# A change to a kernel

A Trainium2 kernel in raw Bass. Each change is traced through the code before it is run; then its result is given, and at the end why.

## The inputs

From the reference program:

~~~python
D_MODEL = 1024
BATCH = 1
SEQ = 512
DEPTH = 1
MEM_LEN = 256
HEAD_DIM = 64
A_HEADS = 8
A_KV_HEADS = 2
A_HALF_WIN = 128
B_HEADS = 8
B_BRANCHES = ((128, 1), (512, 4), (2048, 16))
MIX_WIDTH = (A_HEADS + B_HEADS) * HEAD_DIM
IN_SIZES = (A_HEADS * HEAD_DIM, A_KV_HEADS * HEAD_DIM, A_KV_HEADS * HEAD_DIM,
            B_HEADS * HEAD_DIM, B_HEADS * HEAD_DIM, B_HEADS * HEAD_DIM)
N_BUCKETS = 32
MAX_DISTANCE = 1024
X_HEADS = 4
X_HEAD_DIM = D_MODEL // X_HEADS
N_GROUPS = 4
EXPERTS_PER_GROUP = 8
TOP_K = 2
D_EXPERT = 512
ALPHA = (2.0 * DEPTH) ** 0.25
BETA = (8.0 * DEPTH) ** -0.25
LN_EPS = 1e-5
NEG = -1e30
kernel_name = "hybrid_dilated_window_moe_encoder"
~~~

The reference program's inputs, by name, type and shape:

~~~text
x: float32 [1, 512, 1024]
mem: float32 [1, 256, 1024]
ln_in_g: float32 [1024]
ln_in_b: float32 [1024]
w_in: float32 [1, 1024, 2304]
rel_bias: float32 [32, 16]
sink_a: float32 [1, 8]
norm_a_g: float32 [1, 512]
norm_b_g: float32 [1, 512]
w_out: float32 [1, 1024, 1024]
ln1_g: float32 [1, 1024]
ln1_b: float32 [1, 1024]
xq: float32 [1, 1024, 1024]
xkv: float32 [1, 1024, 2048]
xo: float32 [1, 1024, 1024]
ln2_g: float32 [1, 1024]
ln2_b: float32 [1, 1024]
w_group: float32 [1, 1024, 4]
b_group: float32 [1, 4]
w_router: float32 [1, 1024, 32]
b_router: float32 [1, 32]
w_gate: float32 [1, 4, 8, 1024, 512]
w_up: float32 [1, 4, 8, 1024, 512]
w_down: float32 [1, 4, 8, 512, 1024]
ln3_g: float32 [1, 1024]
ln3_b: float32 [1, 1024]
~~~

## The kernel

This version passes the check below. Parts that the changes do not touch are left out, as marked.

~~~python
from contextlib import ExitStack
import concourse.bass as bass
from concourse import mybir
F32 = mybir.dt.float32
F32R = mybir.dt.float32r
BF16 = mybir.dt.bfloat16
I32 = mybir.dt.int32
U32 = mybir.dt.uint32
ALU = mybir.AluOpType
ACT = mybir.ActivationFunctionType
AX = mybir.AxisListType.X
P = 128
D = 1024
KC = D // P
SEQ = 512
NT = SEQ // P
MEM = 256
MT = MEM // P
HD = 64
XH, XD = 4, 256
NG, EG = 4, 8
NE = NG * EG
FE = 512
FC = FE // P
NR = NG + NE
ALPHA = 2.0 ** 0.25
EPS = 1e-5
BIG = 1e30
HALF = 64
UNIT = 4096
LEVELS = SEQ // P
COLS = (LEVELS + 1) * NE
OOB = 4096
TZW = 896
TZ0 = 384
PLAN = [("memT", 4, "BB", None), ("xk", 8, "AD", None), ("bias", 2, "DD", None), ("xv", 2, "AD", None),
# ... lines 37 to 48 left out
def job_of(name, i):
    return JOBS[name][i]
def evacs(engine, job):
    return sum(letter in (engine, "B") for letter in EVAC[:job + 1])
SLABS = ["xk0", "xk1", "xv0", "xv1", "qa", "kava", "qb", "kb", "vb", "wo0", "wo1", "xq0", "xq1", "xo0", "xo1"]
LAST = dict(xk0=job_of("xk", 3), xk1=job_of("xk", 7), xv0=job_of("xv", 1), xv1=job_of("xv", 3), qa=job_of("qa", 3),
            kava=job_of("va", 0), qb=job_of("qb", 3), kb=job_of("kb", 3), vb=job_of("vb", 3), wo0=job_of("mix", 3),
            wo1=job_of("mix", 7), xq0=job_of("xq", 3), xq1=job_of("xq", 7), xo0=job_of("xo", 3), xo1=job_of("xo", 7))
STAGES = 3
PIECES = 4
POOL_SLABS = ["xv1", "xq0", "xo1"]
PAIRS = [("A", j) for j in range(4)] + [("B", j) for j in range(4)]
def head_of(pair, hb):
    group, j = PAIRS[pair]
    return 2 * j + hb + (8 if group == "B" else 0)
def keys_of(pair, tile):
    if PAIRS[pair][0] == "B":
        return list(range(NT))
    return [k for k in (tile - 1, tile, tile + 1) if 0 <= k < NT]
def build(nc, x, mem, ln_in_g, ln_in_b, w_in, rel_bias, sink_a, norm_a_g, norm_b_g, w_out, ln1_g, ln1_b,
          xq, xkv, xo, ln2_g, ln2_b, w_group, b_group, w_router, b_router, w_gate, w_up, w_down,
          ln3_g, ln3_b, bucket_onehot, band_mask, out):
    y_dram = nc.dram_tensor("y_dram", (2 * SEQ, D), F32, kind="Internal").ap()
    bias_dram = nc.dram_tensor("bias_dram", (16, 1024), F32, kind="Internal").ap()
# ... lines 73 to 81 left out
    with ExitStack() as ctx:
        def sb(name, shape, dt=F32):
            return ctx.enter_context(nc.sbuf_tensor(name, shape, dt))
        def sem(name):
            return ctx.enter_context(nc.semaphore(name))
        PS = ctx.enter_context(nc.psum_tensor("PS", [P, 8, 512], F32))
# ... lines 88 to 90 left out
        Q = sb("Q", [P, 9216])
        def parts(name, start, floats):
            return nc.alloc_sbuf_tensor_at(name, [P, floats], F32R, offset=arena + 4 * start, align_bytes=32)
# ... lines 94 to 104 left out
        H = sb("H", [P, NT, D])
        aT_hi = parts("aT_hi", 6 * UNIT, 4096)[:, :].rearrange("p (k s) -> p k s", k=KC)
        h2T = R2[:, :].rearrange("p (k s) -> p k s", k=KC)
        Y = R2[:, :].rearrange("p (t f) -> p t f", t=NT)
# ... lines 109 to 121 left out
        XKV = sb("XKV", [P, 4096])
        xkT = XKV[:, 0:2048].rearrange("p (k s) -> p k s", k=KC)
        xv = XKV[:, 2048:4096].rearrange("p (t f) -> p t f", t=MT)
        lnG = sb("lnG", [P, D])
        kaT = lambda g: Q[:, 2048:2560] if g == 0 else lnG[:, 0:512]
        lnB = sb("lnB", [P, D])
        XW = sb("XW", [P, 3072])
        toep_a = lambda s: XW[:, s * 3 * P:(s + 1) * 3 * P]
        onehot = XW[0:32, 0:1024]
        maskrow = XW[0:16, 1024:2048]
        biasrow = XW[0:16, 2048:3072]
        xprob = lambda h: (XW[:, 0:1024] if h % 2 == 0 else lnG[:, :]).rearrange("p (t m) -> p t m", t=NT)
        xprobT = XW[:, 1024:3072].rearrange("p (b m s) -> p b m s", b=2, m=MT)
        ident = sb("ident", [P, P])
# ... lines 136 to 153 left out
        rest = Q[:, 6144:7168]
        xg = lambda s: lnG[:, 0:512] if s else Q[:, 6656:7168]
        silu = lnB[:, :].rearrange("p (b f) -> p b f", b=2)
        yrow = lambda u: Q[:, 4608 + 1024 * u:5632 + 1024 * u]
        xgT = lambda u: Q[:, 1024 * u:1024 + 1024 * u].rearrange("p (k s) -> p k s", k=KC)
# ... lines 159 to 186 left out
        before = sb("before", [P, P], BF16)
# ... lines 188 to 194 left out
        x_in = [sem(f"x_in{t}") for t in range(NT)]
        lng_in = [sem(f"lng_in{i}") for i in range(4)]
        slab_in = [sem(f"slab_in{i}") for i in range(STAGES)]
        first_in = [sem(f"first_in{c}") for c in range(PIECES)]
# ... lines 199 to 210 left out
        pair_ok, pair_turned = map(sem, ["pair_ok", "pair_turned"])
        sinkd_ok, sinke_ok, y_ok = map(sem, ["sinkd_ok", "sinke_ok", "y_ok"])
        ssq_ok, rms_ok, yn_ok = map(sem, ["ssq_ok", "rms_ok", "yn_ok"])
        xs_done, xm_done, xe_done, xp_done, xt_done = map(sem, ["xs_done", "xm_done", "xe_done", "xp_done", "xt_done"])
        xpt_act, xpt_dve, xpv_done, xo_act, xo_dve = map(sem, ["xpt_act", "xpt_dve", "xpv_done", "xo_act", "xo_dve"])
        dve_chain, pool_chain, act_chain = map(sem, ["dve_chain", "pool_chain", "act_chain"])
        out_done = sem("out_done")
        router_in = sem("router_in")
        gate_in = [sem(f"gate_in{u}") for u in range(2)]
        gate_w2_in = sem("gate_w2_in")
        up_in = [sem(f"up_in{u}") for u in range(2)]
        down_in = [sem(f"down_in{u}") for u in range(2)]
        part_ok, rest_ok = map(sem, ["part_ok", "rest_ok"])
        parts_act = sem("parts_act")
        logits_done, gexp_in, gexp_ok, chosen_ok, pos_done, table_ok = map(
            sem, ["logits_done", "gexp_in", "gexp_ok", "chosen_ok", "pos_done", "table_ok"])
        pick_ok, idxmm_done, idx_ok, sidx_ok = map(sem, ["pick_ok", "idxmm_done", "idx_ok", "sidx_ok"])
        row_out = [sem(f"row_out{u}") for u in range(2)]
        ht_done, hidt_ok = map(sem, ["ht_done", "hidt_ok"])
        gu_done, silu_ok, hid_ok, down_done, ya_ok, yd_ok, rows_done, rows_ok, xt2_done, xgt_ok = (
            [sem(f"{name}{s}") for s in range(2)]
            for name in ("gu_done", "silu_ok", "hid_ok", "down_done", "ya_ok", "yd_ok", "rows_done", "rows_ok",
                         "xt2_done", "xgt_ok"))
        dve_loop, alpha_ok, comb_ok, comb_used, pool_turn, gatew_ok, weighed_ok = map(
            sem, ["dve_loop", "alpha_ok", "comb_ok", "comb_used", "pool_turn", "gatew_ok", "weighed_ok"])
        gain_ok, scaled_ok, shift_ok = map(sem, ["gain_ok", "scaled_ok", "shift_ok"])
        comb_in = [[sem(f"comb_in{r}_{t}") for t in range(NT)] for r in range(2)]
        block = ctx.enter_context(nc.Block())
        def waits_evac(eng, job):
            eng.wait_ge(evac_act, evacs("A", job))
            eng.wait_ge(evac_dve, evacs("D", job))
        def first_pair(p):
            return isinstance(p, int) and p == 0
        def from_halves(s):
            return PS[:, 2 + s, :].rearrange("p (c b s) -> p c b s", c=4, b=2)
        def col_of(p, u):
            return slice(2 * p + u, 2 * p + u + 1) if isinstance(p, int) else bass.ds(p * 2 + u, 1)
        def flipped(ap):
            return ap.rearrange("p (t s) -> p t s", s=P)[:, :, ::-1]
        def tiles(ap):
            return ap.rearrange("p (t s) -> p t s", s=P)
        def piece(ap, s, c):
            n = KC // PIECES
            return ap[:, n * c:n * c + n, 0:256 if s == "kava" else 512]
        def landings(s):
            i = SLABS.index(s)
            return 16 * (i // STAGES + (i % STAGES > 0))
        def lo_written(eng, name, pieces=PIECES):
            mine = [x for x in SLABS if (x in POOL_SLABS) == (name in POOL_SLABS)]
            eng.wait_ge(lo_pool if name in POOL_SLABS else lo_dve, PIECES * mine.index(name) + pieces)
        def half_tile(ap, i, backwards=False):
            t, half = (i % 4, i // 4) if backwards else (i // 2, i % 2)
            ap = ap[:, 4 * half:4 * half + 4, P * t:P * t + P]
            return ap[:, :, ::-1] if backwards else ap
        @block.sync
        def _(sp):
            for t in range(MT):
                sp.dma_start(memR[:, t, :], mem[0, P * t:P * t + P, :]).then_inc(mem_in[t], 16)
            def load_slab(s):
                i = SLABS.index(s)
                if i >= STAGES:
                    sp.wait_ge(job_done, LAST[SLABS[i - STAGES]] + 1)
                if s == "xq0":
                    sp.wait_ge(pv_done, 32)
                if s == "kava":
                    sp.dma_start(slab(s)[:, :, 0:256], slab_src[s]).then_inc(slab_in[i % STAGES], 16)
                elif i == 0:
                    for c in range(PIECES):
                        sp.dma_start(piece(slab(s), s, c), piece(slab_src[s], s, c)).then_inc(first_in[c], 16)
                else:
                    sp.dma_start(slab(s), slab_src[s]).then_inc(slab_in[i % STAGES], 16)
            load_slab("xk0")
            load_slab("xk1")
            for t in range(NT):
                sp.dma_start(H[:, t, :], x[0, P * t:P * t + P, :]).then_inc(x_in[t], 16)
            sp.dma_start(lnG[:, :], ln_in_g.rearrange("(a f) -> a f", a=1).partition_broadcast(P)).then_inc(lng_in[0], 16)
            sp.dma_start(lnB[:, :], ln_in_b.rearrange("(a f) -> a f", a=1).partition_broadcast(P)).then_inc(lng_in[0], 16)
            load_slab("xv0")
            load_slab("xv1")
            load_slab("qa")
            sp.wait_ge(evac_dve, evacs("D", job_of("bias", 1)))
            sp.dma_start(bias_dram, biasrow).then_inc(bias_out, 16)
            sp.wait_ge(bias_out, 16)
            sp.dma_start(XW[:, :].rearrange("p (h w) -> p h w", h=8),
                         bass.AP(bias_dram.tensor, 1 + TZ0 - P, [[1, P], [1024, 8], [1, 3 * P]])).then_inc(toep_a_in, 16)
            sp.dma_start(nsink[:, :], sink_a.partition_broadcast(P)).then_inc(small_in, 16)
            for s in SLABS[5:11]:
                load_slab(s)
                if s == "kava":
                    for g, gain in enumerate((norm_a_g, norm_b_g)):
                        sp.dma_start(gains[:, 4 * g:4 * g + 4], gain[0].rearrange("(k p) -> p k", p=P),
                                     allow_slow_non_contiguous=True).then_inc(gain_in, 16)
            sp.wait_ge(job_done, job_of("vb", 3) + 1)
            for q in range(8):
                if q >= 4:
                    sp.wait_ge(l_done, 8 * (4 + q // 2 - 1))
                src = bass.AP(bias_dram.tensor, (8 + q) * 1024 + 1, [[1, P], [1, TZW]])
                sp.dma_start(toep_b(q % 4), src).then_inc(toep_b_in[q % 4], 16)
            for s in SLABS[11:15]:
                load_slab(s)
            sp.wait_ge(job_done, LAST["xq1"] + 1)
            sp.dma_start(gate_w(0), gate_src[0]).then_inc(gate_in[0], 16)
            sp.wait_ge(job_done, LAST["xo0"] + 1)
            sp.dma_start(up_w(0), up_src[0]).then_inc(up_in[0], 16)
            sp.dma_start(up_w(1), up_src[1]).then_inc(up_in[1], 16)
            sp.wait_ge(job_done, LAST["xo1"] + 1)
            sp.dma_start(down_w(0), down_src[0]).then_inc(down_in[0], 16)
            sp.dma_start(gate_w(1), gate_src[1]).then_inc(gate_in[1], 16)
            sp.dma_start(down_w(1), down_src[1]).then_inc(down_in[1], 16)
            sp.wait_ge(logits_done, NT)
            sp.dma_start(gate_w2, gate_src[2]).then_inc(gate_w2_in, 16)
            def load_pair(pair, expert):
                for u in range(2):
                    for s in range(2):
                        sp.wait_ge(gu_done[s], pair * 2 + (u - 1))
                    if not (isinstance(pair, int) and (pair, u) == (1, 0)):
                        sp.dma_start(gate_w(u), gate_src[bass.ds(expert + u, 1)].rearrange("a p k n -> p (a k) n")).then_inc(gate_in[u], 16)
                    sp.dma_start(up_w(u), up_src[bass.ds(expert + u, 1)].rearrange("a p k n -> p (a k) n")).then_inc(up_in[u], 16)
                    for s in range(2):
                        sp.wait_ge(down_done[s], pair * 2 + (u - 1))
                    sp.dma_start(down_w(u), down_src[bass.ds(expert + u, 1)].rearrange("a p k n -> p (a k) n")).then_inc(down_in[u], 16)
            load_pair(1, 2)
            with sp.Fori(2, NE // 2) as p:
                load_pair(p, p * 2)
            sp.wait_ge(table_ok, 1)
            pairs = sp.value_load(n_pairs, min_val=NE // 2, max_val=NE // 2 * LEVELS)
            with sp.If(pairs > NE // 2):
                with sp.Fori(NE // 2, pairs, NE // 2) as base:
                    with sp.Fori(0, NE // 2) as p:
                        load_pair(base + p, p * 2)
            for u in range(2):
                sp.wait_ge(row_out[u], pairs * 16)
            y_src = y_dram.rearrange("(r t p) f -> t p r f", r=2, p=P)
            for t in range(NT):
                for r in range(2):
                    sp.dma_start(comb[:, t, r], y_src[t, :, r]).then_inc(comb_in[r][t], 16)
                if t < 2:
                    sp.dma_start((lnG, lnB)[t][:, :], (ln3_g, ln3_b)[t].partition_broadcast(P)).then_inc(lng_in[3], 16)
            for t in range(NT):
                if t < 2:
                    sp.wait_ge(shift_ok, t + 1)
                else:
                    sp.wait_ge(h_ok, 3 * NT + t - 1)
                sp.dma_start(out[0, P * t:P * t + P, :], H[:, t, :]).then_inc(out_done, 16)
            sp.wait_ge(out_done, 16 * NT)
        @block.gpsimd
        def _(pool):
            chain = [0]
            def link(ins):
                chain[0] += 1
                ins.then_inc(pool_chain, 1)
                pool.wait_ge(pool_chain, chain[0])
            link(nc.gpsimd.memset(ident[:, :], 0.0))
            nc.gpsimd.affine_select(out=ident[:, :], in_=ident[:, :], compare_op=ALU.not_equal, fill=1.0, base=0,
                                    pattern=[[-1, P]], channel_multiplier=1).then_inc(ident_ok, 1)
            nc.gpsimd.memset(half_neg[:, :], -0.5)
            nc.gpsimd.iota(iota_e[:, :], [[1, NE]], base=0, channel_multiplier=0, allow_small_or_imprecise_dtypes=True)
            nc.gpsimd.iota(iota_s[:, :], [[1, P]], base=0, channel_multiplier=0, allow_small_or_imprecise_dtypes=True)
            nc.gpsimd.memset(numbers[:, :, 0:1], 1.0)
            nc.gpsimd.iota(numbers[:, :, 1:2], [[0, NT]], base=0, channel_multiplier=1, allow_small_or_imprecise_dtypes=True)
            nc.gpsimd.iota(numbers[:, :, 2:3], [[1, NT]], base=0, channel_multiplier=0, allow_small_or_imprecise_dtypes=True)
            link(nc.gpsimd.memset(ones[:, :], 1.0))
            nc.gpsimd.affine_select(out=before[:, :], in_=ones[:, :], compare_op=ALU.is_gt, fill=0.0, base=0,
                                    pattern=[[1, P]], channel_multiplier=-1).then_inc(consts_ok, 1)
            pool.wait_ge(consts_ok, 1)
            def layer_rstd(n):
                t = n % NT
                pool.wait_ge(var_ok, n + 1)
                link(nc.gpsimd.tensor_scalar(rstd[:, t:t + 1], meanvar[:, t, 1:2], EPS, None, ALU.add))
                nc.gpsimd.tensor_tensor(rstd[:, t:t + 1], rstd[:, t:t + 1], half_neg[:, 0:1], ALU.pow).then_inc(rstd_ok, 1)
            def split_lo(name, pieces=range(PIECES)):
                i = SLABS.index(name)
                for c in pieces:
                    pool.wait_ge(hi_ok, PIECES * i + c + 1)
                    nc.gpsimd.tensor_tensor(piece(slab_lo(i), name, c), piece(slab(name), name, c),
                                            piece(slab_hi(i), name, c).bitcast(F32), ALU.subtract).then_inc(lo_pool, 1)
            for n in range(NT):
                layer_rstd(n)
            split_lo("xv1")
            for g in range(2):
                pool.wait_ge(ssq_ok, NT * (g + 1))
                part = slice(NT * g, NT * g + NT)
                link(nc.gpsimd.tensor_scalar(rms[:, part], ssq[:, part], 1.0 / 512, EPS, ALU.mult, ALU.add))
                nc.gpsimd.tensor_tensor(rms[:, part], rms[:, part], half_neg[:, part], ALU.pow).then_inc(rms_ok, 1)
            def h2_parts(t):
                pool.wait_ge(parts_act, 2 * t + 1)
                nc.gpsimd.tensor_tensor(rest, H[:, t, :], h2_part(0)[:, t, :], ALU.subtract).then_inc(rest_ok, 1)
                pool.wait_ge(rest_ok, t + 1)
                pool.wait_ge(parts_act, 2 * t + 2)
                nc.gpsimd.tensor_tensor(h2_part(2)[:, t, :], rest, h2_part(1)[:, t, :], ALU.subtract).then_inc(part_ok, 1)
                pool.wait_ge(part_ok, t + 1)
            split_lo("xq0", range(0, 2))
            layer_rstd(NT)
            split_lo("xq0", range(2, PIECES))
            for n in range(NT + 1, 2 * NT):
                layer_rstd(n)
            split_lo("xo1")
            for t in range(NT):
                if t >= 2:
                    h2_parts(t - 2)
                layer_rstd(2 * NT + t)
            h2_parts(2)
            h2_parts(3)
            def scatter(u, rows):
                pool.indirect_dma_start(y_dram, bass.IndirectOffsetOnAxis(sidx[0:rows, u:u + 1], 0), yrow(u)[0:rows], None,
                                        bounds_check=2 * SEQ - 1, oob_is_err=False).then_inc(row_out[u], 16)
            pool.wait_ge(table_ok, 1)
            pairs = pool.value_load(n_pairs, min_val=NE // 2, max_val=NE // 2 * LEVELS)
            nc.gpsimd.tensor_scalar(H[:, :, :].rearrange("p t f -> p (t f)"), H[:, :, :].rearrange("p t f -> p (t f)"),
                                    ALPHA, None, ALU.mult).then_inc(alpha_ok, 1)
            def visits(p):
                for u in range(2):
                    now = pool.value_load(countJ[:, col_of(p, u)], min_val=0, max_val=SEQ)
                    pool.wait_ge(sidx_ok, p * 2 + (u + 1))
                    for s in range(2):
                        pool.wait_ge(ya_ok[s], p * 2 + (u + 1))
                        pool.wait_ge(yd_ok[s], p * 2 + (u + 1))
                    pool.sem_inc(pool_turn, 1)
                    with pool.If(now > HALF):
                        scatter(u, P)
                    with pool.Else():
                        scatter(u, HALF)
            visits(0)
            with pool.Fori(1, pairs) as p:
                visits(p)
            pool.sem_inc(pool_turn, 1)
            def first_output(t):
                pool.wait_ge(weighed_ok, t - 1)
                nc.gpsimd.tensor_tensor(H[:, t, :], H[:, t, :], comb[:, t, 0, :], ALU.add).then_inc(comb_ok, 1)
            def shift(t):
                pool.wait_ge(scaled_ok, t + 1)
                nc.gpsimd.tensor_tensor(H[:, t, :], H[:, t, :], lnB[:, :], ALU.add).then_inc(shift_ok, 1)
            pool.wait_ge(alpha_ok, 1)
            pool.wait_ge(lng_in[3], 32)
            layer_rstd(3 * NT)
            shift(0)
            first_output(2)
            layer_rstd(3 * NT + 1)
            first_output(3)
            shift(1)
            layer_rstd(3 * NT + 2)
            layer_rstd(3 * NT + 3)
        @block.scalar
        def _(act):
            act.dma_start(relb[:, :], rel_bias).then_inc(table_in, 16)
            act.dma_start(onehot, bucket_onehot).then_inc(table_in, 16)
            act.dma_start(maskrow, band_mask).then_inc(table_in, 16)
            def load_norm(i, g, b):
                act.wait_ge(h_ok, NT * i)
                act.dma_start(lnG[:, :], g.partition_broadcast(P)).then_inc(lng_in[i], 16)
                act.dma_start(lnB[:, :], b.partition_broadcast(P)).then_inc(lng_in[i], 16)
            def job_copy(job, dst, src, scale=1.0):
                act.wait_ge(job_done, job + 1)
                nc.scalar.activation(dst, src, ACT.Copy, scale=scale).then_inc(evac_act, 1)
            def my_jobs(name):
                return [i for i, job in enumerate(JOBS[name]) if EVAC[job] == "A"]
            def split_hi(name):
                i = SLABS.index(name)
                if i:
                    act.wait_ge(slab_in[i % STAGES], landings(name))
                if i >= 2:
                    act.wait_ge(job_done, LAST[SLABS[i - 2]] + 1)
                for c in range(PIECES):
                    if i == 0:
                        act.wait_ge(first_in[c], 16)
                    if name in ("wo0", "wo1"):
                        for k in range(2 * c, 2 * c + 2):
                            last = nc.scalar.activation(slab_hi(i)[:, k, :], slab(name)[:, k, :], ACT.Copy,
                                                        scale=gains[:, k:k + 1])
                    else:
                        last = nc.scalar.activation(piece(slab_hi(i), name, c), piece(slab(name), name, c), ACT.Copy)
                    last.then_inc(hi_ok, 1)
            def tile_hi(name, i, dst, backwards=False):
                job = job_of(name, i)
                act.wait_ge(job_done, job + 1)
                nc.scalar.activation(half_tile(dst, i, backwards), PS[:, BANK[job], :].rearrange("p (c s) -> p c s", c=4),
                                     ACT.Copy).then_inc(evac_act, 1)
            for i in range(4):
                tile_hi("memT", i, memT_hi)
            split_hi("xk0")
            for i in my_jobs("xk"):
                job_copy(job_of("xk", i), xkT[:, i, :], PS[:, BANK[job_of("xk", i)], 0:MEM])
                if i % 4 == 0:
                    split_hi(("xk1", "xv0")[i // 4])
            split_hi("xv1")
            for i in my_jobs("xv"):
                job_copy(job_of("xv", i), xv[:, i % 2, 512 * (i // 2):512 * (i // 2) + 512], PS[:, BANK[job_of("xv", i)], :])
                for j in range(2 * i, 2 * i + 4):
                    tile_hi("hT", j, aT_hi)
                if i == 0:
                    split_hi("qa")
            for i in my_jobs("qa"):
                job_copy(job_of("qa", i), flipped(qaT[:, i, :]), tiles(PS[:, BANK[job_of("qa", i)], :]), -HD ** -0.5)
                if i == 0:
                    split_hi("kava")
            split_hi("qb")
            act.wait_ge(job_done, job_of("ka", 0) + 1)
            for g in range(2):
                for part in range(2):
                    last = nc.scalar.activation(kaT(g)[HD * part:HD * part + HD, :],
                                                PS[HD * g:HD * g + HD, BANK[job_of("ka", 0)], :], ACT.Copy)
            last.then_inc(evac_act, 1)
            for i in my_jobs("qb"):
                job_copy(job_of("qb", i), flipped(qbT[:, i, :]), tiles(PS[:, BANK[job_of("qb", i)], :]), -HD ** -0.5)
                if i == 0:
                    split_hi("kb")
            for i in my_jobs("kb"):
                job_copy(job_of("kb", i), kbT[:, i, :], PS[:, BANK[job_of("kb", i)], :])
                if i == 0:
                    split_hi("vb")
            act.wait_ge(gain_in, 32)
            for i in my_jobs("vb"):
                job_copy(job_of("vb", i), vb[:, i, :], PS[:, BANK[job_of("vb", i)], :])
                if i == 0:
                    split_hi("wo0")
            def sum_squares(g, t):
                nc.scalar.activation(XW[:, 0:512], Y[:, t, 512 * g:512 * g + 512], ACT.Square,
                                     accum_out=ssq[:, NT * g + t:NT * g + t + 1]).then_inc(ssq_ok, 1)
                act.wait_ge(ssq_ok, NT * g + t + 1)
            for m in range(34):
                if m < 32:
                    for n in (2 * m, 2 * m + 1):
                        w = P * len(keys_of(n // 8, (n // 2) % 4))
                        act.wait_ge(l_done, n + 1)
                        nc.scalar.activation(prob(n % 4)[:, 0:w], prob(n % 4)[:, 0:w], ACT.Exp, bias=nmax[:, n:n + 1],
                                             scale=-1.0, accum_out=rsum[:, n:n + 1]).then_inc(e_done, 1)
                if 1 <= m <= 32:
                    n = 2 * (m - 1)
                    w = P * len(keys_of(n // 8, (n // 2) % 4))
                    act.wait_ge(t_done, n + 1)
                    if n >= 4:
                        act.wait_ge(pv_done, n // 2 - 1)
                    nc.scalar.activation(probT(n % 4)[:, 0:w], PS[:, 4 + n % 2, 0:w], ACT.Copy).then_inc(pt_act, 1)
                if m >= 5 and (m - 2) % 4 == 3 and PAIRS[(m - 2) // 4][0] == "A":
                    act.wait_ge(sinkd_ok, (m - 2) // 4 + 1)
                    nc.scalar.activation(sinkx[:, :], sinkx[:, :], ACT.Exp).then_inc(sinke_ok, 1)
                if m % 4 == 1 and m >= 5:
                    pair = m // 4 - 1
                    act.wait_ge(pv_done, 4 * pair + 4)
                    if pair:
                        act.wait_ge(pair_turned, pair)
                    nc.scalar.activation(pairT, PS[:, 6 + pair % 2, :], ACT.Copy).then_inc(pair_ok, 1)
                if m == 19:
                    act.wait_ge(y_ok, 4)
                    load_norm(1, ln1_g, ln1_b)
                    for t in range(NT):
                        sum_squares(0, t)
            for i in range(4):
                tile_hi("yT", i, yT_hi, backwards=True)
            act.wait_ge(y_ok, 8)
            for t in range(NT):
                sum_squares(1, t)
            for i in range(4, 8):
                tile_hi("yT", i, yT_hi, backwards=True)
            split_hi("wo1")
            split_hi("xq0")
            for i in range(8):
                tile_hi("h1T", i, aT_hi)
            def q_copy(i):
                job_copy(job_of("xq", i), xqT[:, i, :], PS[:, BANK[job_of("xq", i)], :], -XD ** -0.5)
            q_copy(0)
            split_hi("xq1")
            q_copy(2)
            def o_copy(h):
                for c in range(2):
                    act.wait_ge(xpv_done, 2 * h + c + 1)
                    nc.scalar.activation(yT_hi[:, 2 * h + c, :], PS[:, 6 + c, :], ACT.Copy).then_inc(xo_act, 1)
            def exps(h):
                for u in (2 * h, 2 * h + 1):
                    act.wait_ge(xm_done, u + 1)
                    if h >= 2:
                        act.wait_ge(xt_done, h - 1)
                    for i in range(2):
                        nc.scalar.activation(xprob(h)[:, 2 * (u % 2) + i, :], PS[:, u % 4, 256 * i:256 * i + 256], ACT.Exp,
                                             bias=xnmax[:, 2 * u + i:2 * u + i + 1], scale=-1.0,
                                             accum_out=xrsum[:, 2 * u + i:2 * u + i + 1]).then_inc(xe_done, 1)
            def turned(h):
                act.wait_ge(xt_done, h + 1)
                if h >= 2:
                    act.wait_ge(xpv_done, 2 * (h - 1))
                nc.scalar.activation(xprobT[:, h % 2, 0, :], PS[:, 4, :], ACT.Copy).then_inc(xpt_act, 1)
# ... lines 592 to 606 left out
            act.dma_start(router_w[:, :, NG:NR], w_router[0].rearrange("(k p) n -> p k n", p=P)).then_inc(router_in, 16)
            act.dma_start(router_b[:, 0:NG], b_group.partition_broadcast(P)).then_inc(router_in, 16)
            act.dma_start(router_b[:, NG:NR], b_router.partition_broadcast(P)).then_inc(router_in, 16)
            def h2_parts(t):
                act.wait_ge(h_ok, 2 * NT + t + 1)
                nc.scalar.activation(h2_part(0)[:, t, :], H[:, t, :], ACT.Copy).then_inc(parts_act, 1)
                act.wait_ge(rest_ok, t + 1)
                nc.scalar.activation(h2_part(1)[:, t, :], rest, ACT.Copy).then_inc(parts_act, 1)
# ... lines 615 to 626 left out
            act.wait_ge(table_ok, 1)
            pairs = act.value_load(n_pairs, min_val=NE // 2, max_val=NE // 2 * LEVELS)
            def rows_of(s, count):
                act.wait_ge(rows_done[s], count)
                nc.scalar.activation(xg(s), PS[:, 2 + s, :], ACT.Copy).then_inc(rows_ok[s], 1)
            def xgt_of(u, s, count):
                act.wait_ge(xt2_done[s], count)
                dst = xgT(u).rearrange("p (b c) s -> p c b s", b=2)[:, :, :, HALF * s:HALF * s + HALF]
                nc.scalar.activation(dst, from_halves(s), ACT.Copy).then_inc(xgt_ok[s], 1)
# ... lines 636 to 650 left out
                    def silu_of(s):
                        act.wait_ge(gu_done[s], p * 2 + (u + 1))
                        nc.scalar.activation(silu[HALF:P, s, :], PS[0:HALF, s, :], ACT.Silu).then_inc(silu_ok[s], 1)
                    def y_left(s):
                        act.wait_ge(down_done[s], p * 2 + (u + 1))
                        nc.scalar.activation(yrow(u)[HALF * s:HALF * s + HALF, 0:512], PS[0:HALF, 5 + s, :],
                                             ACT.Copy).then_inc(ya_ok[s], 1)
# ... lines 658 to 679 left out
            visits(0)
            with act.Fori(1, pairs) as p:
                visits(p)
            act.wait_ge(gatew_ok, 1)
# ... lines 684 to 691 left out
        def _(dve):
            chain = [0]
            def link(ins):
                chain[0] += 1
                ins.then_inc(dve_chain, 1)
                dve.wait_ge(dve_chain, chain[0])
            def my_jobs(name):
                return [i for i, job in enumerate(JOBS[name]) if EVAC[job] == "D"]
            def job_copy(job, dst, src, scale=1.0):
                dve.wait_ge(job_done, job + 1)
                if scale == 1.0:
                    nc.vector.tensor_copy(dst, src).then_inc(evac_dve, 1)
                else:
                    nc.vector.tensor_scalar(dst, src, scale, None, ALU.mult).then_inc(evac_dve, 1)
            def norm_stats(n):
                t = n % NT
                if n < NT:
                    dve.wait_ge(x_in[t], 16)
                for c in range(2):
                    last = nc.vector.bn_stats(stats[:, t, c, :], H[:, t, 512 * c:512 * c + 512])
                link(last)
                nc.vector.bn_aggr(meanvar[:, t, :], stats[:, t, :, :].rearrange("p c s -> p (c s)")).then_inc(var_ok, 1)
            def norm_apply(n):
                t = n % NT
                dve.wait_ge(var_ok, n + 1)
                dve.wait_ge(lng_in[n // NT], 32)
                link(nc.vector.scalar_tensor_tensor(H[:, t, :], H[:, t, :], meanvar[:, t, 0:1], lnG[:, :],
                                                    ALU.subtract, ALU.mult))
                dve.wait_ge(rstd_ok, n + 1)
                nc.vector.scalar_tensor_tensor(H[:, t, :], H[:, t, :], rstd[:, t:t + 1], lnB[:, :],
                                               ALU.mult, ALU.add).then_inc(h_ok, 1)
            def split_lo(name):
                i = SLABS.index(name)
                for c in range(PIECES):
                    dve.wait_ge(hi_ok, PIECES * i + c + 1)
                    if name in ("wo0", "wo1"):
                        for k in range(2 * c, 2 * c + 2):
                            last = nc.vector.scalar_tensor_tensor(slab_lo(i)[:, k, :], slab(name)[:, k, :], gains[:, k:k + 1],
                                                                  slab_hi(i)[:, k, :].bitcast(F32), ALU.mult, ALU.subtract)
                    else:
                        last = nc.vector.tensor_tensor(piece(slab_lo(i), name, c), piece(slab(name), name, c),
                                                       piece(slab_hi(i), name, c).bitcast(F32), ALU.subtract)
                    last.then_inc(lo_dve, 1)
            def tile_lo(name, i, hi, lo, backwards=False):
                job = job_of(name, i)
                dve.wait_ge(job_done, job + 1)
                dve.wait_ge(evac_act, evacs("A", job))
                nc.vector.tensor_tensor(half_tile(lo, i, backwards), PS[:, BANK[job], :].rearrange("p (c s) -> p c s", c=4),
                                        half_tile(hi, i, backwards).bitcast(F32), ALU.subtract).then_inc(evac_dve, 1)
# ... lines 741 to 857 left out
            def residual(name, i):
                job, hf, t = job_of(name, i), i // 4, i % 4
                cols = slice(512 * hf, 512 * hf + 512)
                dve.wait_ge(job_done, job + 1)
                nc.vector.scalar_tensor_tensor(H[:, t, cols], H[:, t, cols], ALPHA, PS[:, BANK[job], :], ALU.mult,
                                               ALU.add).then_inc(evac_dve, 1)
            def norm(n):
                norm_stats(n)
                norm_apply(n)
# ... lines 867 to 882 left out
            def q_copy(i):
                job_copy(job_of("xq", i), xqT[:, i, :], PS[:, BANK[job_of("xq", i)], :], -XD ** -0.5)
# ... lines 885 to 887 left out
            def o_copy(h):
                for c in range(2):
                    dve.wait_ge(xo_act, 2 * h + c + 1)
                    nc.vector.tensor_tensor(aT_lo[:, 2 * h + c, :], PS[:, 6 + c, :], yT_hi[:, 2 * h + c, :].bitcast(F32),
                                            ALU.subtract).then_inc(xo_dve, 1)
            def minima(h):
                for u in (2 * h, 2 * h + 1):
                    dve.wait_ge(xs_done, u + 1)
                    nc.vector.tensor_reduce(xnmax[:, 2 * u:2 * u + 2], PS[:, u % 4, :].rearrange("p (i m) -> p i m", i=2),
                                            AX, ALU.min).then_inc(xm_done, 1)
            def divided(h):
                for u in (2 * h, 2 * h + 1):
                    dve.wait_ge(xe_done, 2 * u + 2)
                    link(nc.vector.reciprocal(xrinv[:, 2 * u:2 * u + 2], xrsum[:, 2 * u:2 * u + 2]))
                    for i in range(2):
                        row = xprob(h)[:, 2 * (u % 2) + i, :]
                        nc.vector.tensor_scalar(row, row, xrinv[:, 2 * u + i:2 * u + i + 1], None, ALU.mult).then_inc(xp_done, 1)
            def turned(h):
                dve.wait_ge(xt_done, h + 1)
                if h >= 2:
                    dve.wait_ge(xpv_done, 2 * (h - 1))
                nc.vector.tensor_copy(xprobT[:, h % 2, 1, :], PS[:, 5, :]).then_inc(xpt_dve, 1)
# ... lines 910 to 925 left out
            def h2_copy(i):
                if EVAC[job_of("h2T", i)] == "D":
                    job_copy(job_of("h2T", i), half_tile(h2T, i),
                             PS[:, BANK[job_of("h2T", i)], :].rearrange("p (c s) -> p c s", c=4))
# ... lines 930 to 947 left out
            def first_of(dst, values, n, top, at):
                link(reduce(top, values, AX, ALU.max))
                link(tt(dst, values, over(top, n), ALU.is_equal))
                link(stt(dst, dst, -100.0, iota_e[:, 0:n].unsqueeze(1).to_broadcast([P, NT, n]), ALU.mult, ALU.add))
                link(reduce(at, dst, AX, ALU.min))
                link(tt(dst, dst, over(at, n), ALU.is_equal))
# ... lines 954 to 972 left out
            def pick_rows(u, col):
                for t in range(NT):
                    ts(pick(u)[:, t, :], iota_s[:, :], posJ[:, t, col], None, ALU.is_equal)
                    last = ts(ranked(u)[:, t, :], iota_s[:, :], posJ[:, t, col], rankJ[:, t, col], ALU.is_equal, ALU.mult)
                last.then_inc(pick_ok, 1)
# ... lines 978 to 990 left out
            def tokens_of_slots(u, wait_for):
                idx = PS[:, 7, 0:3]
                ts(idxf[:, 0:1], idx[:, 0:1], -0.5, 1.5, ALU.mult, ALU.add)
                ts(idxf[:, 2:3], idx[:, 0:1], 0.0, 1.0 * OOB, ALU.is_equal, ALU.mult)
                ts(idxf[:, 3:4], idx[:, 0:1], 1.0 * SEQ, -1.0 * SEQ, ALU.mult, ALU.add)
                wait_for(ts(idxf[:, 1:2], idx[:, 2:3], 1.0 * P, None, ALU.mult))
                wait_for(tt(idxf[:, 1:2], idxf[:, 1:2], idx[:, 1:2], ALU.add))
                wait_for(stt(idxf[:, 4:5], idxf[:, 1:2], idxf[:, 0:1], idxf[:, 2:3], ALU.mult, ALU.add))
                tt(sidx_next[:, u:u + 1], idxf[:, 4:5], idxf[:, 3:4], ALU.add).then_inc(idx_ok, 1)
# ... lines 1000 to 1008 left out
            dve.wait_ge(table_ok, 1)
            pairs = dve.value_load(n_pairs, min_val=NE // 2, max_val=NE // 2 * LEVELS)
            per_visit = 3
            def visits(p):
                for u in range(2):
                    seen = [0]
                    def loop_link(ins):
                        seen[0] += 1
                        ins.then_inc(dve_loop, 1)
                        dve.wait_ge(dve_loop, p * (2 * per_visit) + (per_visit * u + seen[0]))
# ... lines 1019 to 1025 left out
                    def gated(s):
                        dve.wait_ge(silu_ok[s], p * 2 + (u + 1))
                        tt(hid[HALF * s:HALF * s + HALF, :], silu[HALF:P, s, :], PS[HALF:P, s, :],
                           ALU.mult).then_inc(hid_ok[s], 1)
                    def y_right(s):
                        dve.wait_ge(down_done[s], p * 2 + (u + 1))
                        nc.vector.tensor_copy(yrow(u)[HALF * s:HALF * s + HALF, 512:1024],
                                              PS[HALF:P, 5 + s, :]).then_inc(yd_ok[s], 1)
# ... lines 1034 to 1036 left out
                    with dve.Else():
                        dve.sem_inc(hid_ok[1], 1)
                    dve.wait_ge(ht_done, p * 2 + (u + 1))
                    nc.vector.tensor_copy(hidT(u), PS[:, 4, :].rearrange("p (c s) -> p c s", c=FC)).then_inc(hidt_ok, 1)
# ... lines 1041 to 1048 left out
            visits(0)
            with dve.Fori(1, pairs) as p:
                visits(p)
            dve.wait_ge(gatew_ok, 1)
            for t in range(NT):
# ... lines 1054 to 1063 left out
                if t < 2:
                    dve.wait_ge(var_ok, 3 * NT + t + 1)
                    dve.wait_ge(lng_in[3], 32)
                    stt(H[:, t, :], H[:, t, :], meanvar[:, t, 0:1], lnG[:, :], ALU.subtract, ALU.mult).then_inc(gain_ok, 1)
                else:
                    norm_apply(3 * NT + t)
        @block.tensor
        def _(pe):
            def free(job):
                before = [j for j in range(job) if BANK[j] == BANK[job]]
                if before and EVAC[before[-1]] == "A":
                    pe.wait_ge(evac_act, evacs("A", before[-1]))
                elif before:
                    pe.wait_ge(evac_dve, evacs("D", before[-1]))
            def transposes(job, src, width=4):
                for c in range(width):
                    last = nc.tensor.transpose(PS[:, BANK[job], P * c:P * c + P], src[:, P * c:P * c + P], ident[:, :])
                last.then_inc(job_done, 1)
            def product(dst, lhs, rhs, first_of=None, chunks=(0, KC)):
                for k in range(*chunks):
                    if first_of and k % (KC // PIECES) == 0:
                        lo_written(pe, first_of, k * PIECES // KC + 1)
                    (l_hi, l_lo), (r_hi, r_lo) = lhs(k), rhs(k)
                    nc.tensor.matmul(dst, l_hi, r_hi, start=(k == 0), stop=False)
                    nc.tensor.matmul(dst, l_hi, r_lo, start=False, stop=False)
                    last = nc.tensor.matmul(dst, l_lo, r_hi, start=False, stop=(k == KC - 1))
                return last
            def weight_columns(name, c):
                i, cols = SLABS.index(name), slice(P * c, P * c + P)
                return lambda k: (slab_hi(i)[:, k, cols], slab_lo(i)[:, k, cols])
            def weight_rows(name, cols=slice(0, 512)):
                i = SLABS.index(name)
                return lambda k: (slab_hi(i)[:, k, cols], slab_lo(i)[:, k, cols])
            def act_columns(hi, lo, t):
                return lambda k: (hi[:, k, P * t:P * t + P], lo[:, k, P * t:P * t + P])
            def act_rows(hi, lo, cols=slice(None)):
                return lambda k: (hi[:, k, cols], lo[:, k, cols])
# ... lines 1101 to 1135 left out
            def from_columns(job, name, c):
                free(job)
                product(PS[:, BANK[job], :], weight_columns(name, c), act_rows(aT_hi, aT_lo),
                        name if c == 0 else None).then_inc(job_done, 1)
# ... lines 1140 to 1155 left out
            def scores(n):
                pair, tile, hb = n // 8, (n // 2) % 4, n % 2
                group, j = PAIRS[pair]
                qT, kT = (qaT[:, j, :], kaT(j // 2)) if group == "A" else (qbT[:, j, :], kbT[:, j, :])
                keys = keys_of(pair, tile)
                rows = slice(HD * hb, HD * hb + HD)
                if n >= 4:
                    pe.wait_ge(l_done, n - 3)
                nc.tensor.matmul(PS[:, n % 4, 0:P * len(keys)], qT[rows, P * tile:P * tile + P],
                                 kT[rows, P * keys[0]:P * (keys[-1] + 1)], start=True, stop=True).then_inc(s_done, 1)
            def turn(n):
                keys = keys_of(n // 8, (n // 2) % 4)
                pe.wait_ge(e_done, n + 1)
                if n >= 2:
                    pe.wait_ge(pt_act if n % 2 == 0 else pt_dve, n // 2)
                for c in range(len(keys)):
                    last = nc.tensor.transpose(PS[:, 4 + n % 2, P * c:P * c + P], prob(n % 4)[:, P * c:P * c + P], ident[:, :])
                last.then_inc(t_done, 1)
# ... lines 1174 to 1189 left out
            def turn_pair(pair):
                pe.wait_ge(pair_ok, pair + 1)
                for t in range(NT):
                    last = nc.tensor.transpose(PS[:, 6 + pair % 2, P * t:P * t + P], pairT[:, P * t:P * t + P], ident[:, :])
                last.then_inc(pair_turned, 1)
# ... lines 1195 to 1205 left out
            def transpose_y(i):
                pe.wait_ge(yn_ok, i + 1)
                if i >= 4:
                    pe.wait_ge(y_ok, 8)
                free(job_of("yT", i))
                transposes(job_of("yT", i), Y[:, i % 4, 512 * (i // 4):512 * (i // 4) + 512])
            def transpose_h(name, i, norm):
                pe.wait_ge(h_ok, NT * norm + i // 2 + 1)
                free(job_of(name, i))
                transposes(job_of(name, i), H[:, i // 2, 512 * (i % 2):512 * (i % 2) + 512])
            def dense_out(name, i, slab_name, hi, lo, chunks=(0, KC)):
                job = job_of(name, i)
                if chunks[0] == 0:
                    free(job)
                last = product(PS[:, BANK[job], :], act_columns(hi, lo, i % 4), weight_rows(slab_name), slab_name, chunks)
                if chunks[1] == KC:
                    last.then_inc(job_done, 1)
# ... lines 1223 to 1254 left out
            def xscores(h):
                for u in (2 * h, 2 * h + 1):
                    if h >= 2:
                        pe.wait_ge(xe_done, 2 * (u - 4) + 2)
                    for i in range(2):
                        tile = 2 * (u % 2) + i
                        for c in range(2):
                            last = nc.tensor.matmul(PS[:, u % 4, 256 * i:256 * i + 256],
                                                    xqT[:, 2 * h + c, P * tile:P * tile + P], xkT[:, 2 * h + c, :],
                                                    start=(c == 0), stop=(c == 1))
                    last.then_inc(xs_done, 1)
            def xvalues(h):
                pe.wait_ge(xpt_act, h + 1)
                pe.wait_ge(xpt_dve, h + 1)
                for c in range(2):
                    if h:
                        pe.wait_ge(xo_dve, 2 * (h - 1) + c + 1)
                    for mt in range(MT):
                        last = nc.tensor.matmul(PS[:, 6 + c, :], xv[:, mt, XD * h + P * c:XD * h + P * c + P],
                                                xprobT[:, h % 2, mt, :], start=(mt == 0), stop=(mt == MT - 1))
                    last.then_inc(xpv_done, 1)
            def turn_x(h):
                pe.wait_ge(xp_done, 4 * h + 4)
                if h:
                    pe.wait_ge(xpt_act, h)
                    pe.wait_ge(xpt_dve, h)
                for mt in range(MT):
                    for i in range(NT):
                        last = nc.tensor.transpose(PS[:, 4 + mt, P * i:P * i + P],
                                                   xprob(h)[:, i, P * mt:P * mt + P], ident[:, :])
                last.then_inc(xt_done, 1)
# ... lines 1286 to 1310 left out
            def router(t):
                waits_evac(pe, job_of("h2T", 2 * t + 1))
                for k in range(KC):
                    last = nc.tensor.matmul(PS[:, 4, NR * t:NR * t + NR], h2T[:, k, P * t:P * t + P], router_w[:, k, :],
                                            start=(k == 0), stop=(k == KC - 1))
                last.then_inc(logits_done, 1)
# ... lines 1317 to 1337 left out
            def gather(u, s):
                slots = slice(HALF * s, HALF * s + HALF)
                for t in range(NT):
                    for i in range(3):
                        first, end = (t == 0 and i == 0), (t == NT - 1 and i == 2)
                        nc.tensor.matmul(PS[0:HALF, 2 + s, :], pick(u)[:, t, slots], h2_part(i)[:, t, 0:512], start=first, stop=end)
                        last = nc.tensor.matmul(PS[HALF:P, 2 + s, :], pick(u)[:, t, slots], h2_part(i)[:, t, 512:1024],
                                                start=first, stop=end)
                last.then_inc(rows_done[s], 1)
            def slot_tokens(u):
                for t in range(NT):
                    last = nc.tensor.matmul(PS[:, 7, 0:3], ranked(u)[:, t, :], numbers[:, t, :], start=(t == 0), stop=(t == NT - 1))
                last.then_inc(idxmm_done, 1)
            def turn_rows(s, count):
                pe.wait_ge(rows_ok[s], count)
                for c in range(4):
                    last = nc.tensor.transpose(PS[:, 2 + s, P * c:P * c + P], xg(s)[:, P * c:P * c + P], ident[:, :])
                last.then_inc(xt2_done[s], 1)
# ... lines 1356 to 1370 left out
            pe.wait_ge(table_ok, 1)
            pairs = pe.value_load(n_pairs, min_val=NE // 2, max_val=NE // 2 * LEVELS)
            def visits(p):
                for u in range(2):
# ... lines 1375 to 1378 left out
                    def gate_up(s):
                        slots = slice(HALF * s, HALF * s + HALF)
                        for k in range(KC):
                            nc.tensor.matmul(PS[0:HALF, s, :], xgT(u)[:, k, slots], gate[:, k, :],
                                             start=(k == 0), stop=(k == KC - 1))
                            last = nc.tensor.matmul(PS[HALF:P, s, :], xgT(u)[:, k, slots], up_w(u)[:, k, :],
                                                    start=(k == 0), stop=(k == KC - 1))
                        last.then_inc(gu_done[s], 1)
                    def down(s):
                        slots = slice(HALF * s, HALF * s + HALF)
                        for k in range(FC):
                            nc.tensor.matmul(PS[0:HALF, 5 + s, :], hidT(u)[:, k, slots], down_w(u)[:, k, 0:512],
                                             start=(k == 0), stop=(k == FC - 1))
                            last = nc.tensor.matmul(PS[HALF:P, 5 + s, :], hidT(u)[:, k, slots], down_w(u)[:, k, 512:1024],
                                                    start=(k == 0), stop=(k == FC - 1))
                        last.then_inc(down_done[s], 1)
# ... lines 1395 to 1413 left out
                    slot_tokens(1 - u)
                    pe.wait_ge(hid_ok[0], p * 2 + (u + 1))
                    pe.wait_ge(hid_ok[1], p * 2 + (u + 1))
                    for c in range(FC):
                        last = nc.tensor.transpose(PS[:, 4, P * c:P * c + P], hid[:, P * c:P * c + P], ident[:, :])
# ... lines 1419 to 1436 left out
            visits(1)
            with pe.Fori(2, pairs) as p:
                visits(p)
def shape_tables():
    import numpy as np
    rel = np.arange(1024) - 512
    n = np.abs(rel)
    large = 8 + (np.log(np.maximum(n, 1) / 8) / np.log(1024 / 8) * 8).astype(np.int32)
    bucket = (rel > 0) * 16 + np.where(n < 8, n, np.minimum(large, 15))
    onehot = (np.arange(32)[:, None] == bucket[None]).astype(np.float32)
    reach_b = (n <= 64) * 1 + ((n <= 256) & (rel % 4 == 0)) + (rel % 16 == 0)
    a = np.where(n <= 128, 0.0, BIG)
    b = np.where(reach_b > 0, -np.log(np.maximum(reach_b, 1)), BIG)
    mask = np.concatenate([np.tile(a, (8, 1)), np.tile(b, (8, 1))]).astype(np.float32)
    return onehot, mask
_INS = ["x", "mem", "ln_in_g", "ln_in_b", "w_in", "rel_bias", "sink_a", "norm_a_g", "norm_b_g", "w_out", "ln1_g",
        "ln1_b", "xq", "xkv", "xo", "ln2_g", "ln2_b", "w_group", "b_group", "w_router", "b_router", "w_gate", "w_up",
        "w_down", "ln3_g", "ln3_b"]
def kernel(**inputs):
    import numpy as np
    import concourse.bacc as bacc
    from concourse.bass_utils import run_bass_kernel_spmd
    nc = bacc.Bacc("TRN2", target_bir_lowering=False, num_devices=1)
    arrays = {f"in_{name}": np.ascontiguousarray(inputs[name]) for name in _INS}
    arrays["in_bucket_onehot"], arrays["in_band_mask"] = shape_tables()
    args = [nc.dram_tensor(n, a.shape, mybir.dt.from_np(a.dtype), kind="ExternalInput").ap() for n, a in arrays.items()]
    out = nc.dram_tensor("out_dram", (1, SEQ, D), F32, kind="ExternalOutput").ap()
    build(nc, *args, out)
    result = run_bass_kernel_spmd(nc, [arrays], core_ids=[0])
    return result.results[0]["out_dram"]
~~~

## The check

Each version is built for the chip and then run in the instruction-level simulator with its race detector on. The run must end, and the outputs must be finite and agree with the reference within bounds. A version can fail by a data race, a semaphore race, a deadlock, NaN or inf, wrong values, a read of memory that it has not written, or a refusal by the build. The simulator fills memory that was never written with NaN and refuses most reads of bytes that still belong to an earlier tile.

## Change 1, to the kernel above

~~~diff
--- before.py
+++ after.py
@@ -344,8 +344,9 @@
             for t in range(NT):
                 for r in range(2):
                     sp.dma_start(comb[:, t, r], y_src[t, :, r]).then_inc(comb_in[r][t], 16)
-                if t < 2:
-                    sp.dma_start((lnG, lnB)[t][:, :], (ln3_g, ln3_b)[t].partition_broadcast(P)).then_inc(lng_in[3], 16)
+                if t == 0:
+                    sp.dma_start(lnG[:, :], ln3_g.partition_broadcast(P)).then_inc(lng_in[3], 16)
+                    sp.dma_start(lnB[:, :], ln3_b.partition_broadcast(P)).then_inc(lng_in[3], 16)
             for t in range(NT):
                 if t < 2:
                     sp.wait_ge(shift_ok, t + 1)
@@ -447,8 +448,8 @@
             first_output(2)
             layer_rstd(3 * NT + 1)
             first_output(3)
+            layer_rstd(3 * NT + 2)
             shift(1)
-            layer_rstd(3 * NT + 2)
             layer_rstd(3 * NT + 3)
         @block.scalar
         def _(act):
~~~

### Trace

1. Hunks, in the diff's order.
 - Sync queue, output phase: the `ln3_g` load into `lnG` and the `ln3_b` load into `lnB` are now both issued after the two `comb[:, 0, r]` loads. Before, `lnB` was issued after `comb[:, 1, r]`. Touched: `lnG`, `lnB`, `lng_in[3]`.
 - Pool queue tail: `layer_rstd(3 * NT + 2)` moves ahead of `shift(1)`. Touched: `var_ok`, `rstd`, `pool_chain`, `rstd_ok`, `scaled_ok`, `H[:, 1, :]`, `shift_ok`.

2. Operands of the first hunk. The old tuple gave `lnG`/`ln3_g` at t=0 and `lnB`/`ln3_b` at t=1, and the new lines use the same pairs and the same `partition_broadcast(P)`. There are still two DMAs of +16, so `lng_in[3]` ends at 32. Both printed readers wait for the full total: Pool with `pool.wait_ge(lng_in[3], 32)` and Vector with `dve.wait_ge(lng_in[3], 32)`. The Trainium skill's DMA page warns that a partial count over DMAs sharing a semaphore proves nothing. 32 is the complete sum of both, so that warning is met.

3. Does the earlier `lnB` write overtake a user of its old contents? `silu` is a view of `lnB`, and `xg(1)` is the first half of `lnG`. The Sync queue first runs `sp.wait_ge(row_out[u], pairs * 16)` for u=0 and 1. The last scatter of each u follows Pool's waits on `ya_ok[s]` and `yd_ok[s]` at `p * 2 + (u + 1)`. Those are incremented after `down_done`, which needs `hidT`, which needs `hid`, which the `gated` multiply makes from `silu`. The last `silu` read is therefore finished. Between the old and the new place of the load stand only two `comb` DMA issues and no wait, so no ordering is lost.

4. Could the `comb` loads have ordered `lnB`? Issue order on the queue is not completion order by the DMA page, so those loads never ordered it. Each `comb_in[r][t]` still gets 16 from one DMA, so its waiters see the same counts.

5. Pool tail by hand, NT=4. New order: `layer_rstd(12)`, `shift(0)`, `first_output(2)`, `layer_rstd(13)`, `first_output(3)`, `layer_rstd(14)`, `shift(1)`, `layer_rstd(15)`. Waits in order: `var_ok` 13, `scaled_ok` 1, `weighed_ok` 1, `var_ok` 14, `weighed_ok` 2, `var_ok` 15, `scaled_ok` 2, `var_ok` 16. `rstd_ok` still rises 13, 14, 15, 16 in tile order, and `shift_ok` 1, 2.

6. Can waiting for `var_ok` 15 before `shift(1)` close a cycle? `var_ok` 15 comes from Vector's statistics of tile 2, which follow its t=1 turn. That turn waits on `var_ok` 14 and `lng_in[3]` 32, then emits `gain_ok` 2, with no printed wait on a shift. Tile 2 needs `first_output(2)` (`comb_ok` 1), which Pool has already issued. The printed waiter on `shift_ok` is the Sync queue, in `sp.wait_ge(shift_ok, t + 1)`, and it feeds only output DMAs. The Vector lines 1054 to 1063 and the ScalarE tail 684 to 691 are left out, so a wait on `shift_ok` there cannot be excluded; nothing printed suggests one.

7. The reverse direction: `shift(1)` waits `scaled_ok` 2. Its producer is unprinted; the names suggest ScalarE multiplying by `rstd` after `gain_ok` 2 and `rstd_ok` 14. `layer_rstd(13)` precedes both moved calls, so that supply is intact. Vector's t=2 turn then calls `norm_apply(14)`, waiting `rstd_ok` 15, which now arrives sooner. Only after it does Vector make the `var_ok` 16 that `layer_rstd(15)` needs, and Pool reaches that last. The chain runs forward.

8. Memory in the swap. `layer_rstd(14)` writes `rstd[:, 2:3]` and reads `meanvar[:, 2, 1:2]`; `shift(1)` updates `H[:, 1, :]` from `lnB`. The bytes are disjoint. Inside `layer_rstd`, `link` waits on its own add before the power. `shift` uses no `link`, so the static `chain` count keeps its order. The GPSIMD page warns that consecutive Pool instructions are no barrier between cores, but neither call reads the other's output.

9. Output waits: `shift_ok` 1 and 2 still guard tiles 0 and 1. Between the two increments lie `layer_rstd(13)` and `layer_rstd(14)`, each with a `link` wait, and `shift(1)` waits on `scaled_ok` 2. Tiles 2 and 3 wait `h_ok` 13 and 14, untouched.

10. Weighing: no fault appears. The riskiest new access is the earlier `lnB` write over `silu`, closed by `sp.wait_ge(row_out[u], pairs * 16)`. The remaining doubt is an unseen wait on `shift_ok` in the omitted tails. The forecast is that the version passes.

Verdict before the run: it passes the check (chance of passing: 94 in 100).

### Result

The version passed the check.

## Why change 1 passed

A near version failed with a data race:

~~~text
RaceCondition: Single-core race (core 0)
WRITE(lnB) without proper synchronization with prior op READ(lnB) which is DVE instruction #1098, but this WRITE is only synchronized with DVE instructions through #1087. The current op is SDMA packets on HWDGE queue of SP (qSPDynamicHW) engines 0,1,2,3,4,5,6,7,8,9,10,11,12,13,14,15 (#135 on engine 0).
Prior Instruction I-2746 : DVE TensorTensor wait:S[silu_ok0]>=R[DVE_tmp_2576] out=[dt.float32@Q_set+2048:[[9216, 64], [1, 512]]] in=[dt.float32@lnB_set+65536:[[1024, 64], [1, 512]], dt.float32@PS_set+262144:[[4096, 64], [1, 512]]] op=AluOpType.mult  update:S[hid_ok0]++1
[cut]
~~~

From that version to this one:

~~~diff
--- before.py
+++ after.py
@@ -339,6 +339,4 @@
                     with sp.Fori(0, NE // 2) as p:
                         load_pair(base + p, p * 2)
-            sp.wait_ge(hid_ok[1], pairs * 2)
-            sp.dma_start(lnB[:, :], ln3_b.partition_broadcast(P)).then_inc(lng_in[3], 16)
             for u in range(2):
                 sp.wait_ge(row_out[u], pairs * 16)
@@ -349,4 +347,5 @@
                 if t == 0:
                     sp.dma_start(lnG[:, :], ln3_g.partition_broadcast(P)).then_inc(lng_in[3], 16)
+                    sp.dma_start(lnB[:, :], ln3_b.partition_broadcast(P)).then_inc(lng_in[3], 16)
             for t in range(NT):
                 if t < 2:
~~~

The easiest place to break is the earlier load into `lnB`, because `silu` is a view of those bytes and Vector's `gated` multiply reads them late. The line that keeps it right is `sp.wait_ge(row_out[u], pairs * 16)`, placed before the load. The last scatter follows `yd_ok[s]`, then `down_done[s]`, `hidT`, `ht_done`, and TensorE's waits on both `hid_ok[0]` and `hid_ok[1]`. The printed `gated(s)` attaches its `hid_ok[s]` increment to the multiply that reads `silu`, for s=0 and s=1 alike, so the last `silu` reads are complete.

The near version instead loaded `lnB` after `sp.wait_ge(hid_ok[1], pairs * 2)` alone. Its message names the unordered read: a TensorTensor that waits `silu_ok0`, reads `lnB` and increments `hid_ok0`, which is `gated(0)`. On the branch `with dve.Else():` the count comes from `dve.sem_inc(hid_ok[1], 1)`, likely the increment behind this message. That is a bare increment, and the Trainium skill's PSUM page says a sequencer instruction waits only for dispatch of earlier work. So full `hid_ok[1]` does not prove that `gated(0)` finished. The message agrees: synchronized only through #1087, while the read is #1098. The rule comes from the message and that page.

On a chip. No chip run of this version is shown, and a pass in the simulator leaves that open.

The trace in hindsight. The forecast was right. Step 3 decided it: it found `silu` under `lnB` and followed `row_out` back through `ya_ok`, `yd_ok`, `down_done` and `hidT` to the `gated` multiply. It did not quote TensorE's wait on `hid_ok[0]`, a link that covers the read in the message. The pass settles, for the simulator, step 6's doubt over an unseen wait on `shift_ok`. Steps 6 and 7 rested on left-out lines for `comb_ok`, `scaled_ok` and the making of `var_ok` 16.

When a load into a reused buffer moves earlier, check that the wait before it descends from an increment attached to every last reader or to a later engine instruction on that reader's queue (or a drain there); a bare `sem_inc` on the reader's queue, with no wait or drain before it that covers the reader, does not prove an earlier engine instruction complete.
